# A change to a kernel

A Trainium2 kernel in raw Bass. Each change is traced through the code before it is run; then its result is given, and at the end why.

## The inputs

From the reference program:

~~~python
D_MODEL = 1024
BATCH = 1
SEQ = 256
DEPTH = 2
DEC_BATCH = 8
DEC_SEQ = 1
PAST_LEN = 2048
PAGE_SIZE = 128
A_HEADS = 6
A_NOPE = 64
A_ROPE = 32
A_VDIM = 64
Q_LORA = 256
KV_LORA = 128
ATTN_QBLOCK = 128
B_HEADS = 6
B_HDIM = 64
DIL_PATTERNS = ((128, 1), (512, 4), (2048, 16))
B_MAX_WINDOW = 2048
C_CH = 256
C_WIDTH = 31
A_WIDTH = A_HEADS * A_VDIM
B_WIDTH = B_HEADS * B_HDIM
MIX_WIDTH = A_WIDTH + B_WIDTH + C_CH
IN_COLS = Q_LORA + KV_LORA + A_ROPE + 3 * B_WIDTH + 2 * C_CH
PEER_HEADS = 8
N_KEYS = 128
N_EXPERTS = N_KEYS * N_KEYS
PEER_KDIM = 256
PEER_TOPK = 16
PEER_BLOCK = 128
ROPE_THETA = 10000.0
EPS = 1e-6
NEG_INF = -1e30
kernel_name = "hymba_mla_dilated_conformer_peer_step"
~~~

The reference program's inputs, by name, type and shape:

~~~text
x_prompt: float32 [1, 256, 1024]
x_sample: float32 [8, 1, 1024]
cache_kv_latent: float32 [2, 160, 128, 128]
cache_k_rope: float32 [2, 160, 128, 32]
state_win_k: float32 [2, 8, 2048, 6, 64]
state_win_v: float32 [2, 8, 2048, 6, 64]
state_conv: float32 [2, 8, 30, 256]
page_table: int32 [8, 16]
norm_mix: float32 [2, 1024]
w_in: float32 [2, 1024, 2080]
q_norm: float32 [2, 256]
w_uq: float32 [2, 256, 576]
kv_norm: float32 [2, 128]
w_ukv: float32 [2, 128, 768]
conv_w: float32 [2, 31, 256]
conv_b: float32 [2, 256]
conv_ln_g: float32 [2, 256]
conv_ln_b: float32 [2, 256]
w_out: float32 [2, 1024, 1024]
norm_ffn: float32 [2, 1024]
peer_wq: float32 [2, 1024, 2048]
peer_subkeys: float32 [2, 8, 2, 128, 128]
peer_u: float32 [2, 16384, 1024]
peer_v: float32 [2, 16384, 1024]
norm_final: float32 [1024]
~~~

## The kernel

This version passes the check below. Parts that the changes do not touch are left out, as marked.

~~~python
from contextlib import ExitStack
import numpy as np
import concourse.bass as bass
from concourse import mybir
F32 = mybir.dt.float32
F32R = mybir.dt.float32r
I32 = mybir.dt.int32
U32 = mybir.dt.uint32
ALU = mybir.AluOpType
ACT = mybir.ActivationFunctionType
AX = mybir.AxisListType.X
P = 128
D = 1024
KD = D // P
SEQ, NB = 256, 8
T = SEQ + NB
TOK = [(0, 128), (128, 128), (256, 8)]
DEPTH = 2
PAST, PAGE = 2048, 128
NPG = PAST // PAGE
NH = 6
HP = NH // 2
NOPE, ROPE, LAT = 64, 32, 128
HD = 64
QL = 256
CW, CC = 31, 256
CQ, CKV, KR, QB, KB, VB, GA, GB = 0, 256, 384, 416, 800, 1184, 1568, 1824
ZC = 2080
ZCH = [(0, 416), (416, 384), (800, 384), (1184, 384), (1568, 512)]
UQ = NH * (NOPE + ROPE)
SA, SB = float((NOPE + ROPE) ** -0.5), float(HD ** -0.5)
PH, NK, TOPK = 8, 128, 16
NSUB = 2 * PH
EPS = 1e-6
NEG = -1e30
DIL = (1, 4, 16)
UN = 4
JH = NK // 2
GG = 4
NGRP = SEQ // GG
EXP_TILE = (21, 49, 31)
SLOT_TILE = {0: 28, 1: 57}
PT_TILE, PR_TILE = 39, 41
PAST_STEP = (0, 1, 2, 3, 5, 6, 8, 9)
WINDOW_STEP = (8, 9, 10)
PART_STEP = 11
V_HALF = NK // UN // 2 + 1
HB_TILE, GZ_TILE, GY_TILE, STEP = 1, 6, 44, 4
XO = ((0, 1, 2), (2, 0, 1))
# ... lines 50 to 103 left out
JOBS = job_plan()
NUM = {name: n for n, (name, _) in enumerate(JOBS)}
LATE = {("slot", 0): 6, ("pT",): 7, ("pr",): 6, ("slot", 1): 7, ("hB", 0): 4, ("hB", 1): 5, ("gy",): 6}
BANK = [LATE.get(name, n % 8) for n, (name, _) in enumerate(JOBS)]
PRIOR = [max([m for m in range(n) if BANK[m] == BANK[n]], default=None) for n in range(len(JOBS))]
READ = {}
for _n, (_name, _who) in enumerate(JOBS):
    READ[_name] = (_who, sum(w == _who for _, w in JOBS[:_n + 1]))
def program(nc, A, C, outs):
    (y_p, y_s, lat_p, kr_p, wk_p, wv_p, cv_p, lat_s, kr_s, wk_s, wv_s, cv_s) = outs
    with ExitStack() as ctx:
        def sb(name, shape, dt=F32):
            return ctx.enter_context(nc.sbuf_tensor(name, shape, dt))
        layer_sems = []
        def sem(name):
            s = ctx.enter_context(nc.semaphore(name))
            layer_sems.append(s)
            return s
        now = [0]
        def pair(name):
            return [ctx.enter_context(nc.semaphore(f"{name}{i}")) for i in range(DEPTH)]
        X = sb("X", [P, 3, D])
        ident = sb("ident", [P, P])
        iota = sb("iota", [P, P])
# ... lines 128 to 149 left out
        BIG = SEQ * P
        TAIL = 968
        big = sb("big", [P, BIG + TAIL])
        O_HT, O_HP, O_SLOT = 8192, 8192 + KD * T, 8192 + KD * T + 4096
        with nc.sbuf_tensor("region", [P, O_SLOT + 3 * T], F32) as region:
            pass
        hT = region[:, O_HT:O_HT + KD * T].rearrange("p (k t) -> p k t", k=KD)
# ... lines 157 to 173 left out
        G = big[:, 0:BIG].rearrange("p (q t j) -> p q t j", q=2, j=JH)
        at = [0]
        def cut(n):
            a = at[0]
            at[0] += n
            assert at[0] <= BIG + TAIL, at[0]
            return big[:, a:a + n]
# ... lines 181 to 183 left out
        W_AT = at[0]
# ... lines 185 to 189 left out
        qbT = qkT[:, 0:HP * T].rearrange("p (g t) -> p g t", g=HP)
# ... lines 191 to 221 left out
        yt = z[:, :, 0:CC]
# ... lines 223 to 293 left out
        ps = ctx.enter_context(nc.psum_tensor("ps", [P, 8, 512], F32))
# ... lines 295 to 299 left out
        w_ld = [[ctx.enter_context(nc.semaphore(f"weights_{n}{i}")) for n in ("even", "odd")] for i in range(DEPTH)]
        w_first = [[ctx.enter_context(nc.semaphore(f"first_weights{n}_{i}")) for n in range(2)] for i in range(DEPTH)]
# ... lines 302 to 351 left out
        row_ld = [[ctx.enter_context(nc.semaphore(f"u_or_v_loaded{k}_{i}")) for k in range(UN)] for i in range(DEPTH)]
# ... lines 353 to 372 left out
        f_gld = ctx.enter_context(nc.semaphore("final_gain_loaded"))
        store = ctx.enter_context(nc.semaphore("store"))
        past_ld = ctx.enter_context(nc.semaphore("past_loaded"))
        pastb_ld = ctx.enter_context(nc.semaphore("past_second_half_loaded"))
        pastr_ld = ctx.enter_context(nc.semaphore("past_second_half_rope_loaded"))
        erow_u_ld = [ctx.enter_context(nc.semaphore(f"u_rows_gathered{b}")) for b in range(NB)]
        erow_v_ld = [ctx.enter_context(nc.semaphore(f"v_rows_gathered{b}")) for b in range(NB)]
        rows_ready = ctx.enter_context(nc.semaphore("past_rows_ready"))
        scp_ld = ctx.enter_context(nc.semaphore("sample_scores_spread"))
        tq_ld = ctx.enter_context(nc.semaphore("sample_tops_paired"))
        past_asked = ctx.enter_context(nc.semaphore("past_asked"))
        consts_ld = ctx.enter_context(nc.semaphore("consts_loaded"))
        identR_set = ctx.enter_context(nc.semaphore("identity_r_set"))
        hsel_set = ctx.enter_context(nc.semaphore("head_selector_set"))
        ones_set = ctx.enter_context(nc.semaphore("ones_set"))
        pool_done = ctx.enter_context(nc.semaphore("gpsimd_at_layer_end"))
        cleared = ctx.enter_context(nc.semaphore("layer_cleared"))
        begun = ctx.enter_context(nc.semaphore("layer_begun"))
        x_ready = ctx.enter_context(nc.semaphore("first_rows_final"))
        f_out, f_y = (ctx.enter_context(nc.semaphore(n)) for n in
                                     ("final_stored", "final_y"))
        moved = {"V": moved_v, "A": moved_a}
        def wait_moved(eng, *name):
            who, n = READ[name]
            eng.wait_ge(moved[who][now[0]], n)
        def bank(*name):
            return ps[:, BANK[NUM[name]]]
        def arrive(eng, *name):
            eng.wait_ge(product[now[0]], NUM[name] + 1)
            return bank(*name)
        def layer_begin(eng, l):
            now[0] = l
            if l:
                eng.wait_ge(cleared, l)
                eng.nop().then_inc(begun, 1)
        def L(name, l):
            a = A[name][bass.ds(l, 1)]
            names = " ".join("abcdef"[:len(a.shape) - 1])
            return a.rearrange(f"o {names} -> (o {names.split(' ')[0]}) {' '.join(names.split(' ')[1:])}")
        def O(ap, l):
            a = ap[bass.ds(l, 1)]
            names = "abcdef"[:len(a.shape) - 1]
            return a.rearrange(f"o {' '.join(names)} -> (o {names[0]}) {' '.join(names[1:])}")
        WCH = ([("w_in", c0, n) for c0, n in ZCH] + [("w_out", 512 * c, 512) for c in range(2)]
               + [("peer_wq", 512 * c, 512) for c in range(4)])
        W_LAST = [NUM["z", c, 2] + 1 for c in range(5)] + [NUM["xo", c, XO[c][2]] + 1 for c in range(2)]
        W_LAST += [NUM["pq", 4 * c + 3] + 1 for c in range(4)]
        def wview(n):
            k = WCH[n][2]
            at_n = wslot[n % 2] if n >= 2 else big[:, W_AT + n * 3328:W_AT + n * 3328 + 3328]
            return at_n[:, 0:KD * k].rearrange("p (k c) -> p k c", k=KD)
        block = ctx.enter_context(nc.Block())
        @block.sync
        def _(sp):
            sp.dma_start(ident[:, :], C["ident"]).then_inc(consts_ld, 16)
            sp.dma_start(iota[:, :], C["iota"]).then_inc(consts_ld, 16)
            sp.dma_start(rope[:, :, :], C["rope"]).then_inc(consts_ld, 16)
            sp.dma_start(sub[:, :], C["sub"]).then_inc(consts_ld, 16)
# ... lines 431 to 439 left out
            for l in range(DEPTH):
                now[0] = l
                def load_w(n):
                    if n in (5, 6):
                        sp.wait_ge(product[now[0]], NUM["ol", 2 * n - 5] + 1)
                    elif n >= 4:
                        sp.wait_ge(product[now[0]], W_LAST[n - 2])
                    name, c0, k = WCH[n]
                    src = L(name, l).rearrange("(k p) c -> p k c", p=P)[:, :, c0:c0 + k]
                    sp.dma_start(wview(n), src).then_inc(w_ld[now[0]][n % 2], 16)
                def window_rows(name, b, d):
                    lo = PAST - 128 * d
                    rows = L(name, l)[b, lo:PAST, :, :]
                    return rows.rearrange("(k r) h c -> k r (h c)", r=d)[:, 0, :]
                def load_gain(m):
                    with nc.allow_non_contiguous_dma(reason="per-channel gains, a few KB"):
                        sp.dma_start(g_mix, L("norm_mix", m).rearrange("(k p) -> p k", p=P)).then_inc(gm_ld[m], 16)
                def load_first(m, i):
                    n, k = i // KD, i % KD
                    name, c0, cols = WCH[n]
                    sp.dma_start(wview(n)[:, k, :], L(name, m)[P * k:P * k + P, c0:c0 + cols]).then_inc(w_first[m][n], 16)
# ... lines 461 to 486 left out
                def load_kw(b):
                    if b >= 1:
                        wait_moved(sp, "qbc", b - 1)
                    for i, d in enumerate(DIL):
                        sp.dma_start(kw[:, i, :], window_rows("state_win_k", b, d)).then_inc(kw_ld, 16)
                def load_vw(b):
                    if b >= 2:
                        sp.wait_ge(product[now[0]], NUM["ol", (1152 * (b - 1) - 1) // 2048] + 1)
                    for i, d in enumerate(DIL):
                        sp.dma_start(vw_of[b][:, i, :], window_rows("state_win_v", b, d)).then_inc(vw_ld[b], 16)
# ... lines 497 to 523 left out
                def load_row(src, j, k):
                    sp.dma_start(rows_t[k], src[:, bass.ds(j, 1), :].rearrange("i o d -> i (o d)")).then_inc(row_ld[now[0]][k], 16)
# ... lines 526 to 541 left out
                with sp.Fori(0, NB - 1) as b:
                    u_tiles(b, False)
                u_tiles(NB - 1, True)
                def v_tiles(it):
                    for k in range(UN):
                        sp.wait_ge(v_low[now[0]], it * (2 * UN) + (2 * k + 2))
                        load_row(v_l, it * UN + (k + UN), k)
# ... lines 549 to 587 left out
                def load_past(b, name, done):
                    row = bass.IndirectOffsetOnAxis(ap=pidx[:, b:b + 1].bitcast(U32), axis=0)
                    dst = past_of[b] if name == "cache_kv_latent" else pastr[:, b % 4]
                    pool.indirect_dma_start(dst.rearrange("p g c -> p (g c)"), None,
                                            A[name].rearrange("l n (s t) c -> (l n s) (t c)", s=8), row).then_inc(done, 16)
# ... lines 593 to 595 left out
                def put(dst, src):
                    pool.dma_start(dst, src).then_inc(store, 16)
                    n_st[0] += 16
                def put_tokens(prompt, sample, col, n, rows=2):
                    for t in range(2):
                        put(O(prompt, l)[0, 128 * t:128 * t + 128], z[:, t, col:col + n])
                    put(sample, z[0:NB, 2, col:col + n])
# ... lines 603 to 639 left out
                def gather(name, b, done):
                    row = bass.IndirectOffsetOnAxis(ap=eidx[:, b:b + 1].bitcast(U32), axis=0)
                    pool.indirect_dma_start(gath[b % 2], None, A[name].rearrange("l e d -> (l e) d"), row).then_inc(done, 16)
# ... lines 643 to 649 left out
                    if b < 2:
                        pool.wait_ge(gz_ready[now[0]], NB - 1 + b)
                    else:
                        pool.wait_ge(gy_used[now[0]], b // 2)
                    gather("peer_v", b, erow_v_ld[b])
                pool.nop().then_inc(pool_done, 1)
        @block.tensor
        def _(pe):
            def begin(*name):
                n = NUM[name]
                if PRIOR[n] is not None:
                    wait_moved(pe, *JOBS[PRIOR[n]][0])
                return ps[:, BANK[n]]
            def turn(*name, parts):
                o = begin(*name)
                for src, rows, cols, c0 in parts:
                    mm = pe.transpose(o[0:cols, c0:c0 + rows], src, ident[0:rows, 0:rows])
                mm.then_inc(product[now[0]], 1)
            def dense(name, parts, n_out, cols, conv=False, each=None):
                o = begin(*name)
                for i, (lhs, rhs) in enumerate(parts):
                    if each:
                        wait_moved(pe, each, i)
                    if conv and i == 2 * HP:
                        wait_moved(pe, "ycT", 1)
                    mm = pe.matmul(o[0:n_out, 0:cols], lhs, rhs, start=(i == 0), stop=(i == len(parts) - 1))
                mm.then_inc(product[now[0]], 1)
            def dense_few(name, parts, n_out, cols):
                o = begin(*name)
                sub = cols // 4
                for i, (lhs, rhs) in enumerate(parts):
                    for g in range(4):
                        mm = pe.matmul(o[32 * g:32 * g + n_out, sub * g:sub * g + sub], lhs, rhs[:, sub * g:sub * g + sub],
                                       start=(i == 0), stop=(i == len(parts) - 1), skip_group_check=True)
                mm.then_inc(product[now[0]], 1)
            def tokens(src, c0, n=128):
                return [(src[0:m, t, c0:c0 + n], m, n, t0) for t, (t0, m) in enumerate(TOK)]
            pe.wait_ge(consts_ld, 16 * 24)
            pe.wait_ge(ones_set, 1)
            pe.wait_ge(identR_set, 1)
            for l in range(DEPTH):
                layer_begin(pe, l)
                pe.wait_ge(hn_ready, 3)
                for k in range(KD):
                    turn("hT", k, parts=tokens(hn, k * 128))
                for c, (c0, n) in enumerate(ZCH):
                    if c < 2:
                        pe.wait_ge(w_first[l][c], 16 * KD)
                    else:
                        pe.wait_ge(w_ld[now[0]][c % 2], 16 * (c // 2))
                    for t, (t0, m) in enumerate(TOK):
                        parts = [(hT[:, k, t0:t0 + m], wview(c)[:, k, :]) for k in range(KD)]
                        if t < 2:
                            dense(("z", c, t), parts, m, n, each="hT" if c == 0 and t == 0 else None)
                        else:
                            dense_few(("z", c, t), parts, m, n)
                pe.wait_ge(lat_ready, 1)
                for k in range(2):
                    turn("cqT", k, parts=tokens(z, CQ + 128 * k))
                pe.wait_ge(lat_ready, 3)
                turn("ckvT", parts=tokens(z, CKV))
                turn("krT", parts=[(krr[0:m, t, :, :].rearrange("p r c -> p (r c)"), m, 128, t0) for t, (t0, m) in enumerate(TOK)])
                pe.wait_ge(uq_ld, 48)
                turn("ukT", parts=[(wuk[:, 128 * g:128 * g + 128], 128, 128, g * 128) for g in range(HP)])
                wait_moved(pe, "cqT", 1)
                for t, (t0, m) in enumerate(TOK):
                    for n in range(2):
                        dense(("q", t, n), [(cqT[:, k, t0:t0 + m], wuq[:, k, n * 288:(n + 1) * 288]) for k in range(2)], m, 288)
                pe.wait_ge(qk_ready, 1)
                for g in range(HP):
                    turn("qbT", g, parts=tokens(z, QB + 128 * g))
                for g in range(HP):
                    turn("kbT", g, parts=tokens(z, KB + 128 * g))
                pe.wait_ge(q_ready, 1)
                for g in range(HP):
                    turn("qnT", g, parts=tokens(q, 128 * g))
                for g, hs in enumerate((4, 2)):
                    turn("qrT", g, parts=tokens(q, NH * NOPE + 128 * g, 32 * hs))
                turn("qrS", parts=[(qrr[0:NB, h, :, :].rearrange("p r c -> p (r c)"), NB, 128, h * NB)
                                   for h in range(NH)])
                wait_moved(pe, "qnT", HP - 1)
                for h in range(NH):
                    r0 = 64 * (h % 2)
                    dense(("qlT", h), [(ukT[r0:r0 + 64, h // 2, :], qnT[r0:r0 + 64, h // 2, :])], 128, T)
                for t in range(2):
                    dense(("va", t), [(ckvT[:, 128 * t:128 * t + 128], wuv)], 128, 384)
                pe.wait_ge(conv_ld, 32)
# ... lines 737 to 741 left out
                    turn("gT", c, parts=tokens(z, GA + 128 * c))
                wait_moved(pe, "qlT", NH - 1)
                wait_moved(pe, "va", 1)
                def scores(u):
                    o = begin("S", u)
                    h = u % NH
                    for i, c0 in ((0, 0), (1, 128)):
                        K = 128 * (i + 1)
                        qs = slice(128 * i, 128 * i + 128)
                        if u < NH:
                            r0 = 32 * (h % 4)
                            pe.matmul(o[:, c0:c0 + K], qlT[:, h, qs], ckvT[:, 0:K], start=True, stop=False)
                            mm = pe.matmul(o[:, c0:c0 + K], qrT[r0:r0 + 32, h // 4, qs], krT[r0:r0 + 32, 0:K], start=False, stop=True)
                        else:
                            r0 = 64 * (h % 2)
                            mm = pe.matmul(o[:, c0:c0 + K], qbT[r0:r0 + 64, h // 2, qs], kbT[r0:r0 + 64, h // 2, 0:K], start=True, stop=True)
                    mm.then_inc(product[now[0]], 1)
                def turn_probs(u):
                    if u < NH:
                        pe.wait_ge(exp_ready, u + 1)
                    else:
                        pe.wait_ge(cnt_ready, u - NH + 1)
                    turn("PT", u, parts=[(prob[:, u % 2, 128 * i:128 * i + 128], 128, 128, 128 * i) for i in range(3)])
                def mix_values(u):
                    wait_moved(pe, "PT", u)
                    o = begin("O", u)
                    v = [va[:, t, 64 * u:64 * u + 64] if u < NH else z[:, t, VB + 64 * (u - NH):VB + 64 * (u - NH) + 64] for t in range(2)]
                    pt = probT[:, u % 2, :]
                    pe.matmul(o[:, 0:64], pt[:, 0:128], v[0], start=True, stop=True)
                    pe.matmul(o[:, 64:128], pt[:, 128:256], v[0], start=True, stop=False)
                    pe.matmul(o[:, 64:128], pt[:, 256:384], v[1], start=False, stop=True).then_inc(product[now[0]], 1)
                def turn_past(b):
                    if b == 0:
                        pe.wait_ge(past_ld, l * (16 * NB) + 16 * NB)
                    if b == 4:
                        pe.wait_ge(pastb_ld, l * (16 * 4) + 16 * 4)
                    for g in range(4):
                        turn("cT", b, g, parts=[(past_of[b][:, 4 * g + i, :], 128, 128, 128 * i) for i in range(4)])
                    if b == 4:
                        pe.wait_ge(pastr_ld, l * (16 * 4) + 16 * 4)
                    turn("rT", b, parts=[(pastr[:, b % 4, 4 * g:4 * g + 4, :].rearrange("p g c -> p (g c)"), 128, 128, 128 * g) for g in range(4)])
                def score_past(b):
                    wait_moved(pe, "rT", b)
                    o = begin("SC", b)
                    for g in range(4):
                        pe.matmul(o[32 * g:32 * g + 32, :], qlS[:, b, :], cT[:, g, :], start=True, stop=False, skip_group_check=True)
                    for i in range(4):
                        for g in range(4):
                            mm = pe.matmul(o[32 * g:32 * g + NH, 128 * i:128 * i + 128], qrB[:, b, i, :], rT[:, g, :],
                                           start=False, stop=True, skip_group_check=True)
                    mm.then_inc(product[now[0]], 1)
                def turn_past_probs(b):
                    pe.wait_ge(lexp_ready, b + 1)
                    turn("PP", b, parts=[(Pm[:, 128 * i:128 * i + 128], 128, 128, 128 * i) for i in range(4)])
                def mix_past(b):
                    wait_moved(pe, "PP", b)
                    o = begin("ol", b)
                    for i in range(4):
                        for g in range(4):
                            mm = pe.matmul(o[32 * g:32 * g + 32, 0:LAT], PPs[:, b % 2, i, 32 * g:32 * g + 32], past_of[b][:, 4 * g + i, :],
                                           start=(i == 0), stop=(i == 3), skip_group_check=True)
                    mm.then_inc(product[now[0]], 1)
                def mix_window(n):
                    o = begin("ow", n)
                    pe.matmul(o[:, 0:386], zer, z[0:NB, 2, QB:QB + 386], start=True, stop=False, skip_group_check=True)
                    for d in range(4):
                        rows = NB if d == 3 else P
                        for g in range(4):
# ... lines 810 to 812 left out
                            val = z[0:NB, 2, VB:VB + 384] if d == 3 else vw_of[b][:, d, :]
                            pe.matmul(o[32 * g:32 * g + NH, 0:384], STw[0:rows, b, d, :], val, start=False, stop=False, skip_group_check=True)
                        for g in range(4):
                            mm = pe.matmul(o[32 * g:32 * g + NH, 384:386], STw[0:rows, 4 * n + g, d, :], ones[0:rows, 0:2],
                                           start=False, stop=(d == 3), skip_group_check=True)
                    mm.then_inc(product[now[0]], 1)
                pe.wait_ge(spread_set, 1)
                o = begin("ext")
                pe.matmul(o[0:NB, 0:48], ckvT[:, SEQ:T], qlS[:, :, 0:NH], start=True, stop=False)
                pe.matmul(o[0:NB, 0:48], krT[0:32, SEQ:T], qrB[0:32, :, 0, :], start=False, stop=True).then_inc(product[now[0]], 1)
                for s in range(2 * NH + 2):
                    if s < 2 * NH:
# ... lines 825 to 831 left out
                    if s < NB:
                        dense(("qbc", s), [(ident[0:NB, s:s + 1].to_broadcast([NB, P]), z[0:NB, 2, QB:QB + 384])], 128, 384)
                    if s >= 2:
                        mix_values(s - 2)
# ... lines 836 to 851 left out
                    if s == WINDOW_STEP[2] + 2:
                        wait_moved(pe, "ow", 1)
                        o = begin("owT")
                        for h in range(NH):
                            r0 = 64 * (h % 2)
                            for n, src in enumerate((owS, owS2)):
                                c0 = NB * (h // 2) + 4 * n
                                mm = pe.matmul(o[r0:r0 + 64, c0:c0 + 4], src[:, 64 * h:64 * h + 64],
                                               ident.rearrange("p (g h) -> p h g", g=4)[:, h, :], start=True, stop=True, skip_group_check=True)
                        mm.then_inc(product[now[0]], 1)
                        pe.wait_ge(wout_ready, 1)
                        turn("wT", parts=[(ein[:, 0:4, :].rearrange("p g h -> p (g h)"), NB, 128, 0)])
                    if s == WINDOW_STEP[2] + 3:
                        pe.wait_ge(wsel_ready, 1)
                        wait_moved(pe, "ol", NB - 1)
                        o = begin("olT")
                        pe.matmul(o[:, 0:48], z[0:NB, 2, CKV:CKV + LAT], wnew.rearrange("p b h -> p (b h)"), start=True, stop=False, skip_group_check=True)
                        for b in range(NB):
                            mm = pe.matmul(o[:, NH * b:NH * b + NH], olr[:, b, :], wsel[:, b, :], start=False, stop=True, skip_group_check=True)
                        mm.then_inc(product[now[0]], 1)
                wait_moved(pe, "O", 2 * NH - 1)
                for g in range(2 * HP):
                    turn("mT", g, parts=[(oAB[:, t, 128 * g:128 * g + 128], 128, 128, 128 * t) for t in range(2)])
                wait_moved(pe, "olT")
                o = begin("os")
                for h in range(NH):
                    r0 = 64 * (h % 2)
                    mm = pe.matmul(o[r0:r0 + 64, NB * (h // 2):NB * (h // 2) + NB], wuv[:, HD * h:HD * h + HD], olT[:, :, h],
                                   start=True, stop=True, skip_group_check=True)
                mm.then_inc(product[now[0]], 1)
                pe.wait_ge(y_ready, 1)
                for t, (t0, m) in enumerate(TOK):
                    turn("yt", t, parts=[(yT[:, c, t0:t0 + m], 128, m, 128 * c) for c in range(2)])
                pe.wait_ge(ln_ready, 3)
                for c in range(2):
                    turn("ycT", c, parts=tokens(yt, 128 * c))
                wait_moved(pe, "mT", 5)
                wait_moved(pe, "os")
                for c in range(2):
                    pe.wait_ge(w_ld[now[0]][(5 + c) % 2], 16 * ((5 + c) // 2))
                    for t in XO[c]:
                        t0, m = TOK[t]
                        parts = [(mixT[:, k, t0:t0 + m], wview(5 + c)[:, k, :]) for k in range(KD)]
                        if t < 2:
                            dense(("xo", c, t), parts, m, 512, conv=(c == 0 and t == 0))
                        else:
                            dense_few(("xo", c, t), parts, m, 512)
                pe.wait_ge(hn_ready, 6)
                for k in range(KD):
                    turn("fT", k, parts=tokens(hf, k * 128))
                pe.wait_ge(sk_ld, 16 * NSUB)
                for g in range(4):
                    turn("skT", g, parts=[(sk[:, 4 * g + i, :], 128, 128, 128 * i) for i in range(4)])
                for g in range(5):
                    if g < 4:
                        w = 7 + g
                        pe.wait_ge(w_ld[now[0]][w % 2], 16 * (w // 2))
                        for n in range(4 * g, 4 * g + 4):
                            dense(("pq", n), [(wview(w)[:, k, 128 * (n % 4):128 * (n % 4) + 128], hT[:, k, :]) for k in range(KD)], 128, T,
                                  each="fT" if n == 0 else None)
                    if g:
                        wait_moved(pe, "pq", 4 * g - 1)
                        for t in (2, 0, 1):
                            t0, m = TOK[t]
                            o = begin("s", t, g - 1)
                            for i in range(4):
                                n = 4 * g - 4 + i
                                mm = pe.matmul(o[0:m, 128 * i:128 * i + 128], pqT[:, n, t0:t0 + m], skT[:, n, :], start=True, stop=True)
                            mm.then_inc(product[now[0]], 1)
                def slots(t):
                    m = TOK[t][1]
                    turn("slot", t, parts=[(sel[0:m, t, s, :], m, 128, 128 * s) for s in range(3)])
                def turn_u(j):
                    pe.wait_ge(row_ld[now[0]][j % UN], 16 * (j // UN + 1))
                    for half in range(2):
                        if j >= 2:
                            pe.wait_ge(uT_low, 2 * (j - 2) + half + 1)
                        for i in range(4):
                            c = 4 * half + i
                            u0 = 1024 * (j % UN) + 128 * c
                            mm = pe.transpose(ps[:, 2 * (j % 2) + half, 128 * i:128 * i + 128].bitcast(F32R), rows_r[:, u0:u0 + 128], identR[:, :])
                        mm.then_inc(turned, 1)
                def z_of(j):
                    if j >= 2:
                        pe.wait_ge(gelu_done, j - 1)
                    for half in range(2):
                        pe.wait_ge(uT_low, 2 * j + half + 1)
                        for c in range(4 * half, 4 * half + 4):
                            for n, (a, b) in enumerate(((0, 0), (0, 1), (1, 0))):
                                mm = pe.matmul(ps[:, 4 + j % 2, 0:SEQ], uT[j % 2][a][:, 128 * c:128 * c + 128], hp[b][:, c, :],
                                               start=(c == 0 and n == 0), stop=(c == KD - 1 and n == 2))
                    mm.then_inc(z_prod, 1)
                def gates(g):
                    pe.wait_ge(hotA_ready, g + 1)
                    pe.wait_ge(hotB_ready, g + 1)
                    pe.wait_ge(hotC_ready, g + 1)
                    if g >= 2:
                        pe.wait_ge(g_used, g - 1)
                        pe.wait_ge(g_moved, g - 1)
                    for k in range(GG):
                        mm = pe.matmul(ps[:, 6 + g % 2, 128 * k:128 * k + 128], hotA[g % 2][:, k, :], hotB[g % 2][:, k, :], start=True, stop=True)
                    mm.then_inc(g_prod, 1)
                wait_moved(pe, "s", 1, 3)
# ... lines 955 to 976 left out
                def y_of(j):
                    pe.wait_ge(w_ready[now[0]], j + 1)
                    for half in range(2):
                        pe.wait_ge(v_low[now[0]], 2 * j + half + 1)
                        for t in range(2):
                            for n, (a, b) in enumerate(((0, 0), (0, 1), (1, 0))):
                                mm = pe.matmul(ps[:, 2 * half + t, :], wp[j % UN][a][:, 128 * t:128 * t + 128],
                                               vp[j % 2][b][:, 512 * half:512 * half + 512], start=(j == 0 and n == 0),
                                               stop=(j == NK - 1 and n == 2), skip_group_check=True)
                        mm.then_inc(y_prod[now[0]], 1)
                pe.wait_ge(uT_low, 2 * NK)
                for j in range(NK):
                    y_of(j)
                    if j == HB_TILE:
# ... lines 991 to 993 left out
                        for half in range(2):
                            o = begin("hB", half)
                            for i in range(4):
                                mm = pe.matmul(o[:, 128 * i:128 * i + 128], hSx[:, 4 * half + i, :, :].rearrange("p b i -> p (b i)"),
                                               ident[:, :], start=True, stop=True)
                            mm.then_inc(product[now[0]], 1)
                    b = (j - GY_TILE) // STEP
                    if 0 <= b < NB and b % 2 and j == GY_TILE + STEP * b:
                        if b == 1:
                            pe.wait_ge(coef_ready[now[0]], NB)
                            o_y = begin("gy")
                        pe.wait_ge(erow_v_ld[b - 1], l * 16 + 16)
                        pe.wait_ge(erow_v_ld[b], l * 16 + 16)
                        for half in range(2):
                            for i in range(2):
                                g = 2 * half + i
                                mm = pe.matmul(o_y[32 * g:32 * g + NB, 0:512], coef[:, b - 1 + i, :], gath[i][:, 512 * half:512 * half + 512],
                                               start=(b == 1), stop=(b == NB - 1), skip_group_check=True)
                        mm.then_inc(product[now[0]] if b == NB - 1 else gy_used[now[0]], 1)
                pe.wait_ge(product[now[0]], len(JOBS))
        @block.scalar
        def _(act):
            def read(*name):
                who, n = READ[name]
                seen[0] += 1
                assert who == "A" and n == seen[0], name
                return arrive(act, *name)
# ... lines 1021 to 1023 left out
            for l in range(DEPTH):
                layer_begin(act, l)
                seen[0] = 0
                def first_norm(dst, n):
                    act.wait_ge(x_ready, 2 * l + n)
                    act.activation(dst[:, 0, :], X[:, 0, :], ACT.Square, scale=float(D ** -0.5), accum_out=stat[:, 0:1]).then_inc(sqa_ready, 1)
                    act.wait_ge(sqa_ready, n)
                    act.activation(stat[:, 0:1], stat[:, 0:1], ACT.Sqrt, bias=stat[:, 12:13]).then_inc(std_ready, 1)
                def roots(k, cols):
                    act.wait_ge(sq_ready, k[0])
                    act.activation(stat[:, cols], stat[:, cols], ACT.Sqrt).then_inc(std_ready, 1)
# ... lines 1035 to 1037 left out
                for k in range(1, KD, 2):
                    o = read("hT", k)
                    act.activation(hT[:, k, :], o[:, 0:T], ACT.Copy, scale=g_mix[:, k:k + 1]).then_inc(moved_a[now[0]], 1)
                act.wait_ge(small_ld, 16 * 9)
                act.wait_ge(pad_set, 2)
# ... lines 1043 to 1097 left out
                for s in range(2 * NH + 2):
# ... lines 1099 to 1114 left out
                    if 1 <= s <= 2 * NH:
                        o = read("PT", s - 1)
                        act.copy(probT[:, (s - 1) % 2, :], o[:, 0:384]).then_inc(moved_a[now[0]], 1)
                    if s - 1 in PAST_STEP:
# ... lines 1119 to 1149 left out
                for t, (t0, m) in enumerate(TOK):
                    o = read("yt", t)
                    act.copy(yt[0:m, t, :], o[0:m, 0:CC]).then_inc(moved_a[now[0]], 1)
                roots((4,), slice(9, 12))
                for c in range(2):
# ... lines 1155 to 1164 left out
                for k in range(1, KD, 2):
                    o = read("fT", k)
                    act.activation(hT[:, k, :], o[:, 0:T], ACT.Copy, scale=g_ffn[:, k:k + 1]).then_inc(moved_a[now[0]], 1)
                for g in range(4):
                    o = read("skT", g)
                    act.copy(skT[:, 4 * g:4 * g + 4, :].rearrange("p n c -> p (n c)"), o[:, 0:512]).then_inc(moved_a[now[0]], 1)
                wait_moved(act, "fT", KD - 2)
                wait_moved(act, "fT", KD - 1)
                act.copy(hS, hT[:, :, SEQ:T])
                act.copy(hp[0], hT[:, :, 0:SEQ]).then_inc(h_high, 1)
                for g in range(5):
                    if g < 4:
# ... lines 1177 to 1184 left out
                def slots(t):
                    t0, m = TOK[t]
                    o = read("slot", t)
                    act.copy(slotT[:, :, t0:t0 + m], o[:, 0:384].rearrange("p (s c) -> p s c", s=3)[:, :, 0:m]).then_inc(moved_a[now[0]], 1)
                def turned_high(j):
                    for half in range(2):
                        act.wait_ge(turned, 2 * j + half + 1)
                        act.copy(uT[j % 2][0][:, 512 * half:512 * half + 512], ps[:, 2 * (j % 2) + half, :]).then_inc(uT_high, 1)
                def onehots(g):
                    if g >= 1:
                        act.wait_ge(hotC_ready, g)
                    for k in range(2):
                        act.activation(hotB[g % 2][:, 2 + k, :], iota[:, :], ACT.Abs, bias=slotT[:, 1, GG * g + 2 + k:GG * g + 3 + k], scale=-1.0).then_inc(dist_ready, 1)
                    for k in range(2):
                        tk = slice(GG * g + 2 + k, GG * g + 3 + k)
                        act.wait_ge(dist_ready, 2 * g + k + 2)
                        e = act.activation(hotB[g % 2][:, 2 + k, :], hotB[g % 2][:, 2 + k, :], ACT.Relu, bias=slotT[:, 2, tk], scale=nw[:, tk])
                    e.then_inc(hotC_ready, 1)
# ... lines 1203 to 1241 left out
                def v_parts(j):
                    act.wait_ge(row_ld[now[0]][j % UN], 16 * (NK // UN + j // UN + 1))
                    for half in range(2):
                        if j >= 2:
                            act.wait_ge(y_prod[now[0]], 2 * (j - 2) + half + 1)
                        h = slice(512 * half, 512 * half + 512)
                        act.copy(vp[j % 2][0][:, h], rows_t[j % UN][:, h]).then_inc(v_high[now[0]], 1)
                def w_parts(j):
                    if j >= UN:
                        act.wait_ge(y_prod[now[0]], 2 * (j - UN) + 2)
                    act.copy(wp[j % UN][0], G[:, j // JH, :, j % JH]).then_inc(w_high[now[0]], 1)
# ... lines 1253 to 1278 left out
        def _(dve):
            steps, seen, last_tap = [0], [0], [0, 0]
            def step(ins):
                steps[0] += 1
                ins.then_inc(vstep[now[0]], 1)
                return steps[0]
            def settle():
                dve.wait_ge(vstep[now[0]], steps[0])
            def read(*name):
                who, n = READ[name]
                seen[0] += 1
                assert who == "V" and n == seen[0], name
                return arrive(dve, *name)
            def square(dst, t):
                m = TOK[t][1]
                dve.tensor_tensor_reduce(dst[0:m, t, :], X[0:m, t, :], X[0:m, t, :], 1.0 / D, EPS, ALU.mult, ALU.add,
                                         stat[0:m, t:t + 1]).then_inc(sq_ready, 1)
            def rotate(x1, x2, cos, sin, ta, tb):
                step(dve.tensor_tensor(ta, x1, sin, ALU.mult))
                step(dve.tensor_tensor(tb, x2, sin, ALU.mult))
                settle()
                step(dve.tensor_tensor(x1, x1, cos, ALU.mult))
                step(dve.tensor_tensor(x2, x2, cos, ALU.mult))
                settle()
                step(dve.tensor_tensor(x1, x1, tb, ALU.subtract))
                return dve.tensor_tensor(x2, x2, ta, ALU.add)
# ... lines 1305 to 1307 left out
            dve.memset(stat[:, 12:13], EPS).then_inc(x_ready, 1)
            dve.tensor_copy(identR[:, :], ident[:, :]).then_inc(identR_set, 1)
            dve.tensor_reduce(hsel[:, 0:32], ident.rearrange("p (g h) -> p h g", g=4), AX, ALU.add).then_inc(hsel_set, 1)
            dve.wait_ge(hsel_set, 1)
            dve.tensor_reduce(hsel[:, 32:33], hsel[:, NH:32], AX, ALU.add)
            dve.tensor_scalar(pidx[:, :], pages[:, :], 8.0, sub[:, 0:1], ALU.mult, ALU.add).then_inc(rows_ready, 1)
            for l in range(DEPTH):
# ... lines 1315 to 1329 left out
                def plain(dst, t):
                    m = TOK[t][1]
                    dve.tensor_scalar(dst[0:m, t, :], X[0:m, t, :], stat[0:m, t:t + 1], None, ALU.mult).then_inc(hn_ready, 1)
                norm(hn, 1, 1, plain)
                dve.wait_ge(gm_ld[now[0]], 16)
                for k in range(0, KD, 2):
                    o = read("hT", k)
                    dve.tensor_scalar(hT[:, k, :], o[:, 0:T], g_mix[:, k:k + 1], None, ALU.mult).then_inc(moved_v[now[0]], 1)
                dve.wait_ge(small_ld, 16 * 9)
                wait_moved(dve, "z", 0, 2)
# ... lines 1340 to 1357 left out
                def cut3(a, n):
                    return a[:, 0:3 * n].rearrange("p (t c) -> p t c", t=3)
# ... lines 1360 to 1382 left out
                for g in range(HP):
                    o = read("qbT", g)
                    dve.tensor_copy(qbT[:, g, :], o[:, 0:T]).then_inc(moved_v[now[0]], 1)
                for g in range(HP):
                    o = read("kbT", g)
# ... lines 1388 to 1406 left out
                def tap(n):
                    j, c = n // 2, n % 2
                    y, x, w = yT[:, c, 0:SEQ], gT[:, c, j:j + SEQ], cwT[:, c, j:j + 1]
                    if j == 0:
                        last_tap[c] = step(dve.tensor_scalar(y, x, w, g_cb[:, c:c + 1], ALU.mult, ALU.add))
                    else:
                        dve.wait_ge(vstep[now[0]], last_tap[c])
                        last_tap[c] = step(dve.scalar_tensor_tensor(y, x, w, y, ALU.mult, ALU.add))
                def past_max(b):
                    o = arrive(dve, "SC", b)
                    step(dve.tensor_reduce(mxs[:, b:b + 1], o[:, 0:512], AX, ALU.max))
                    settle()
                    dve.tensor_scalar(nms[:, b:b + 1], mxs[:, b:b + 1], -SA, None, ALU.mult).then_inc(nms_ready, 1)
                def window_scores(b):
                    o = read("qbc", b)
                    dve.wait_ge(kw_ld, 48 * (b + 1))
                    step(dve.tensor_tensor(kprod, kw[:, 0:2, :], o[:, 0:384].unsqueeze(1).to_broadcast([P, 2, 384]), ALU.mult))
                    dve.tensor_tensor(kpr2, kw[:, 2, :], o[:, 0:384], ALU.mult).then_inc(moved_v[now[0]], 1)
                    settle()
                    step(dve.tensor_reduce(STw[:, b, 0:2, :], kprod.rearrange("p d (h c) -> p d h c", h=NH), AX, ALU.add))
                    wait_moved(dve, "qbc", b)
                    step(dve.tensor_reduce(STw[:, b, 2, :], kpr2.rearrange("p (h c) -> p h c", h=NH), AX, ALU.add))
                    settle()
                def window_new():
                    step(dve.tensor_tensor(kprod[0:NB, 0, :], z[0:NB, 2, QB:QB + 384], z[0:NB, 2, KB:KB + 384], ALU.mult))
                    settle()
                    step(dve.tensor_reduce(kprod[0:NB, 1, 0:NH], kprod[0:NB, 0, :].rearrange("p (h c) -> p h c", h=NH), AX, ALU.add))
                    step(dve.tensor_scalar(kpr2[0:NB, 0:NB], ident[0:NB, 0:NB], -1.0, -NEG, ALU.add, ALU.mult))
                    settle()
                    step(dve.tensor_tensor(STw[0:NB, :, 3, :], kprod[0:NB, 1, 0:NH].unsqueeze(1).to_broadcast([NB, NB, NH]),
                                           kpr2[0:NB, 0:NB].unsqueeze(2).to_broadcast([NB, NB, NH]), ALU.add))
                    settle()
                    dve.tensor_reduce(smx.rearrange("p (b h) -> p b h", b=NB), STw.rearrange("p b g h -> p b h g"), AX, ALU.max).then_inc(smx_ready, 1)
                def window_diag():
                    o = read("mx")
                    dve.tensor_reduce(smc[0:48, 0:1], o[0:48, 0:128], AX, ALU.max).then_inc(moved_v[now[0]], 1)
                    wait_moved(dve, "mx")
                    dve.tensor_scalar(sdg[0:48, :], ident[0:48, 0:48], smc[0:48, 0:1], None, ALU.mult).then_inc(sdg_ready, 1)
                def window_less_max():
                    o = read("mb")
                    for b in range(NB):
                        e = dve.tensor_tensor(STw[:, b, :, :], STw[:, b, :, :], o[:, NH * b:NH * b + NH].unsqueeze(1).to_broadcast([P, 4, NH]), ALU.subtract)
                        if b < NB - 1:
                            step(e)
                    e.then_inc(moved_v[now[0]], 1)
                def window_probs():
                    dve.wait_ge(sexp_ready, 1)
                    new = STw[:, :, 3, :]
                    dve.tensor_scalar(new, new, float(len(DIL)), None, ALU.mult).then_inc(stw_ready, 1)
# ... lines 1456 to 1480 left out
                def window_sums(n):
                    o = arrive(dve, "ow", n)
                    step(dve.tensor_tensor(rdw[:, n:n + 1], o[:, 384:385], hsel[:, 32:33], ALU.add))
                    settle()
                    dve.reciprocal(rdw[:, n:n + 1], rdw[:, n:n + 1]).then_inc(wden_ready, 1)
                def window_out():
                    o = read("owT")
                    dve.tensor_copy(mixT[:, 3:6, SEQ:T], o[:, 0:24].rearrange("p (g b) -> p g b", g=3)).then_inc(moved_v[now[0]], 1)
                def part_weights():
                    o = read("wT")
                    dve.tensor_tensor(wsel, hsel[:, 0:NH].unsqueeze(1).to_broadcast([P, NB, NH]),
                                      o[:, 0:NB].unsqueeze(2).to_broadcast([P, NB, NH]), ALU.mult).then_inc(moved_v[now[0]], 1)
                    wait_moved(dve, "wT")
                    dve.nop().then_inc(wsel_ready, 1)
                o = read("ext")
                dve.tensor_tensor(extT, o[0:NB, 0:48].rearrange("p (b h) -> p b h", b=NB),
                                  ident[0:NB, 0:NB].unsqueeze(2).to_broadcast([NB, NB, NH]), ALU.mult).then_inc(moved_v[now[0]], 1)
                wait_moved(dve, "ext")
                step(dve.tensor_reduce(snew, extT.rearrange("p b h -> p h b"), AX, ALU.add))
# ... lines 1500 to 1571 left out
                for t, (t0, m) in enumerate(TOK):
                    wait_moved(dve, "yt", t)
                    step(dve.bn_stats(bnst[0:m, t, 0:6], yt[0:m, t, :]))
                    settle()
# ... lines 1576 to 1586 left out
                for c in range(2):
# ... lines 1588 to 1591 left out
                    dve.tensor_tensor(mixT[:, 6 + c, :], ycs[:, 2, :], ycs[:, c, :], ALU.mult).then_inc(moved_v[now[0]], 1)
                    wait_moved(dve, "ycT", c)
                for c in range(2):
                    for t in XO[c]:
# ... lines 1596 to 1610 left out
                for k in range(0, KD, 2):
                    o = read("fT", k)
                    dve.tensor_scalar(hT[:, k, :], o[:, 0:T], g_ffn[:, k:k + 1], None, ALU.mult).then_inc(moved_v[now[0]], 1)
                def top16(*rows):
                    done = [steps[0]] * len(rows)
                    def each(op):
                        for i, r in enumerate(rows):
                            dve.wait_ge(vstep[now[0]], done[i])
                            done[i] = step(op(*r))
# ... lines 1620 to 1653 left out
                def first(t, g):
                    wait_moved(dve, "s", t, g)
                    return top16(*[(top[:, t, i, :], topi[:, t, i, :].bitcast(U32), sc[:, t, i, :]) for i in range(4 * g, 4 * g + 4)])
# ... lines 1657 to 1713 left out
                for g in range(3):
# ... lines 1715 to 1717 left out
                    if g == 0:
                        dve.wait_ge(h_high, 1)
                        dve.tensor_tensor(hp[1], hT[:, :, 0:SEQ], hp[0], ALU.subtract).then_inc(h_low, 1)
                def turned_low(j):
                    for half in range(2):
                        h = slice(512 * half, 512 * half + 512)
                        dve.wait_ge(uT_high, 2 * j + half + 1)
                        dve.tensor_tensor(uT[j % 2][1][:, h], ps[:, 2 * (j % 2) + half, :], uT[j % 2][0][:, h], ALU.subtract).then_inc(uT_low, 1)
                def onehots(g):
                    if g == 0:
                        wait_moved(dve, "slot", 1)
                    if g >= 2:
                        dve.wait_ge(g_prod, g - 1)
                    ta = slotT[:, 0, GG * g:GG * g + GG].unsqueeze(2).to_broadcast([P, GG, P])
                    dve.tensor_tensor(hotA[g % 2], iota[:, :].unsqueeze(1).to_broadcast([P, GG, P]), ta, ALU.is_equal).then_inc(hotA_ready, 1)
                    for k in range(2):
                        tk = slice(GG * g + k, GG * g + k + 1)
                        e = dve.tensor_scalar(hotB[g % 2][:, k, :], iota[:, :], slotT[:, 1, tk], slotT[:, 2, tk], ALU.is_equal, ALU.mult)
                    e.then_inc(hotB_ready, 1)
                def gate_rows(g):
                    dve.wait_ge(g_prod, g + 1)
                    dve.wait_ge(gelu_done, JH + g + 1)
                    if g < NGRP - 1:
                        dve.wait_ge(g_moved, g + 1)
                    o = ps[:, 6 + g % 2, :].rearrange("p (a b) -> p a b", a=GG)
                    a = G[:, 0, GG * g:GG * g + GG, :]
                    dve.tensor_tensor(a, a, o[:, :, 0:JH], ALU.mult)
                    a = G[:, 1, GG * g:GG * g + GG, 0:g + 1]
                    dve.tensor_tensor(a, a, o[:, :, JH:JH + g + 1], ALU.mult).then_inc(g_used, 1)
# ... lines 1747 to 1750 left out
                for j in range(NK):
# ... lines 1752 to 1763 left out
                    if j == PT_TILE:
                        dve.tensor_copy(rsel.rearrange("p (b k) -> p b k", b=NB),
                                        ident[0:TOPK, 0:TOPK].unsqueeze(1).to_broadcast([TOPK, NB, TOPK])).then_inc(rsel_set, 1)
                    if j == PR_TILE:
                        o = read("pr")
# ... lines 1769 to 1780 left out
                def v_low_part(j):
                    for half in range(2):
                        h = slice(512 * half, 512 * half + 512)
                        dve.wait_ge(v_high[now[0]], 2 * j + half + 1)
                        dve.tensor_tensor(vp[j % 2][1][:, h], rows_t[j % UN][:, h], vp[j % 2][0][:, h], ALU.subtract).then_inc(v_low[now[0]], 1)
                def w_low_part(j):
                    dve.wait_ge(w_high[now[0]], j + 1)
                    dve.tensor_tensor(wp[j % UN][1], G[:, j // JH, :, j % JH], wp[j % UN][0], ALU.subtract).then_inc(w_ready[now[0]], 1)
# ... lines 1789 to 1829 left out
                    def gained(dst, t):
                        m = TOK[t][1]
                        dve.scalar_tensor_tensor(dst[0:m, t, :], X[0:m, t, :], stat[0:m, t:t + 1], gfin[0:m, :], ALU.mult, ALU.mult).then_inc(f_y, 1)
                    dve.wait_ge(f_gld, 16)
                    norm(fin, 3, 7, gained)
def constants():
# ... lines 1836 to 1850 left out
    return {
        "ident": np.eye(P, dtype=f),
        "iota": np.tile(np.arange(P, dtype=f), (P, 1)),
# ... lines 1854 to 1858 left out
_OUTS = [(1, SEQ, D), (NB, 1, D), (DEPTH, 1, SEQ, LAT), (DEPTH, 1, SEQ, ROPE), (DEPTH, 1, SEQ, NH, HD), (DEPTH, 1, SEQ, NH, HD),
         (DEPTH, 1, CW - 1, CC), (DEPTH, NB, 1, LAT), (DEPTH, NB, 1, ROPE), (DEPTH, NB, PAST, NH, HD), (DEPTH, NB, PAST, NH, HD),
         (DEPTH, NB, CW - 1, CC)]
def kernel(**inputs):
# ... lines 1863 to 1866 left out
    for name, a in inputs.items():
        a = np.ascontiguousarray(a)
        arrays[f"in_{name}"] = a
        A[name] = nc.dram_tensor(f"in_{name}", a.shape, mybir.dt.from_np(a.dtype), kind="ExternalInput").ap()
    for name, a in constants().items():
        arrays[f"const_{name}"] = a
        C[name] = nc.dram_tensor(f"const_{name}", a.shape, F32, kind="ExternalInput").ap()
    outs = [nc.dram_tensor(f"out_{i}", s, F32, kind="ExternalOutput").ap() for i, s in enumerate(_OUTS)]
# ... lines 1875 to 1878 left out
~~~

## The check

Each version is built for the chip and then run in the instruction-level simulator with its race detector on. The run must end, and the outputs must be finite and agree with the reference within bounds. A version can fail by a data race, a semaphore race, a deadlock, NaN or inf, wrong values, a read of memory that it has not written, or a refusal by the build. The simulator fills memory that was never written with NaN and refuses most reads of bytes that still belong to an earlier tile.

## Change 1, to the kernel above

~~~diff
--- before.py
+++ after.py
@@ -665,6 +665,10 @@
                 for src, rows, cols, c0 in parts:
                     mm = pe.transpose(o[0:cols, c0:c0 + rows], src, ident[0:rows, 0:rows])
                 mm.then_inc(product[now[0]], 1)
+            def keep_busy(name, n):
+                o = begin(*name)
+                for i in range(n):
+                    pe.matmul(o[:, 0:512].rearrange("p (a b) -> p a b", a=4), ident[:, :], iota[:, :].unsqueeze(1).to_broadcast([P, 4, P]), start=True, stop=True)
             def dense(name, parts, n_out, cols, conv=False, each=None):
                 o = begin(*name)
                 for i, (lhs, rhs) in enumerate(parts):
@@ -689,6 +693,8 @@
             pe.wait_ge(identR_set, 1)
             for l in range(DEPTH):
                 layer_begin(pe, l)
+                if l:
+                    keep_busy(("hT", 0), 5)
                 pe.wait_ge(hn_ready, 3)
                 for k in range(KD):
                     turn("hT", k, parts=tokens(hn, k * 128))
@@ -715,6 +721,7 @@
                 for t, (t0, m) in enumerate(TOK):
                     for n in range(2):
                         dense(("q", t, n), [(cqT[:, k, t0:t0 + m], wuq[:, k, n * 288:(n + 1) * 288]) for k in range(2)], m, 288)
+                keep_busy(("qbT", 0), 2)
                 pe.wait_ge(qk_ready, 1)
                 for g in range(HP):
                     turn("qbT", g, parts=tokens(z, QB + 128 * g))
@@ -757,6 +764,8 @@
                             mm = pe.matmul(o[:, c0:c0 + K], qbT[r0:r0 + 64, h // 2, qs], kbT[r0:r0 + 64, h // 2, 0:K], start=True, stop=True)
                     mm.then_inc(product[now[0]], 1)
                 def turn_probs(u):
+                    if u >= 5:
+                        keep_busy(("PT", u), 2)
                     if u < NH:
                         pe.wait_ge(exp_ready, u + 1)
                     else:
@@ -879,9 +888,11 @@
                     mm = pe.matmul(o[r0:r0 + 64, NB * (h // 2):NB * (h // 2) + NB], wuv[:, HD * h:HD * h + HD], olT[:, :, h],
                                    start=True, stop=True, skip_group_check=True)
                 mm.then_inc(product[now[0]], 1)
+                keep_busy(("yt", 0), 2)
                 pe.wait_ge(y_ready, 1)
                 for t, (t0, m) in enumerate(TOK):
                     turn("yt", t, parts=[(yT[:, c, t0:t0 + m], 128, m, 128 * c) for c in range(2)])
+                keep_busy(("ycT", 0), 3)
                 pe.wait_ge(ln_ready, 3)
                 for c in range(2):
                     turn("ycT", c, parts=tokens(yt, 128 * c))
@@ -896,6 +907,7 @@
                             dense(("xo", c, t), parts, m, 512, conv=(c == 0 and t == 0))
                         else:
                             dense_few(("xo", c, t), parts, m, 512)
+                keep_busy(("fT", 0), 5)
                 pe.wait_ge(hn_ready, 6)
                 for k in range(KD):
                     turn("fT", k, parts=tokens(hf, k * 128))
~~~

### Trace

1. The diff by hunk.
   - (a) New helper `keep_busy(name, n)`: `begin(*name)`, then n matmuls into all 512 columns of that job's bank, with operands `ident` and `iota`. No increment.
   - (b) Layer 1 only: five into the bank of `("hT", 0)`, after `layer_begin`, before `hn_ready`.
   - (c) Two into `("qbT", 0)`, before `qk_ready`.
   - (d) Two into `("PT", u)` for u = 5..11, before `exp_ready` or `cnt_ready`.
   - (e) Two into `("yt", 0)`, three into `("ycT", 0)`.
   - (f) Five into `("fT", 0)`, before `hn_ready` 6.

2. Helper operands. `ident` is [128,128] fp32. `iota` is [128,128] repeated over four blocks with step 0, so 512 moving columns. The output is 128 partitions × 512 fp32 = 2 KiB, one bank. The Trainium skill's PSUM page allows 512 fp32 per matmul, and only one bank. Both sources are loaded before `pe.wait_ge(consts_ld, 16 * 24)`, and the printed later uses only read them. Legal and initialised.

3. Do the missing increments disturb `product`? `arrive` waits for `NUM[name] + 1`; only the real `turn` increments. The dummies add none, so job counts stay aligned.

4. Sites (c), (e), (f): can a dummy overwrite unread results? For `fT` 0, `begin` executes `wait_moved(pe, *JOBS[PRIOR[n]][0])`, so the bank's preceding job has been moved out. The real `turn` follows with no other PE job between, repeats that wait, and overwrites the columns its reader uses. `job_plan` is hidden, so the predecessor's name is not known, but the wait names it whatever it is.

5. Site (d), trips u = 5, 8, 11. The helper waits on the same predecessor that `turn("PT", u)` needs anyway, and PE issues nothing else between. Moving that wait ahead of `exp_ready` (6 for u = 5) or `cnt_ready` (3 for u = 8, 6 for u = 11) could only deadlock if the predecessor's reader needed that very transpose; the old `turn` would then have stuck too. Accumulation bits: dummies and transposes are issued in PE order, and the PSUM page says matmuls complete in program order, so WAW is ordered.

6. Site (b). `for c, (name, _)` style numbering gives `BANK = n % 8`, with `LATE` naming no `hT`. If `("hT", 0)` is job 0, it has bank 0 and `PRIOR` None; that `hT` leads the list is suggested by PE order, since `job_plan` is not printed. Any `PRIOR` job would in any case be in the current layer's numbering. So what protects bank 0 in layer 1?

7. Last writers of bank 0 in layer 0: `y_of(j)` writes `ps[:, 2 * half + t, :]`, so half 0, t = 0 is bank 0, through j = 127. These sums must be read out after the final `y_prod[0]` increments (up to 256). The readout lies in omitted lines, but `gained` and the following layer use `X`, so it must happen there. `y` is not a job name with a moved count in `begin`'s path.

8. PE's route from `y_of(127)` to the dummy: `pe.wait_ge(product[now[0]], len(JOBS))`, whose last `gy` increment falls at j = 44 + 28 = 72; then `eng.wait_ge(cleared, 1)`; a nop; then `begin`. Formerly the next gate was `pe.wait_ge(hn_ready, 3)`, which follows normalisation of `X`, hence the y readout. The new matmuls precede it.

9. Could `cleared` already include the y readout? The clear itself is not printed. Evidence on its position: the semaphores of the V stage (`y_prod`, `v_high`, `v_low`, `w_high`, `w_ready`, `row_ld`, `product`) are all indexed by layer, which is needed only if clearing happens while that stage still runs. Also ACT in layer 1 waits `x_ready` ≥ 2·1 + 1 = 3 after its own `layer_begin`, a non-layer semaphore named `first_rows_final`. That wait would be idle if `cleared` already followed the finished rows. So clearing appears to precede the `X` update.

10. Consequence: PE can write bank 0 with `start=True` while the y sums there are still being read. The PSUM page says a TensorE write and another engine's access to one bank and quadrant together raise a collision, with no arbitration. Ordering from `hn_ready` arrives too late for the five dummies.

11. Weighing. Sites (c) to (f) are closed by `begin`'s moved wait. Site (b) has no printed wait on the y readout, and the layer-indexed semaphores indicate that `cleared` gives none. Were the clear placed after the readout, the version would pass; that is the remaining doubt. The detector would meet an unordered PSUM access before any value comparison. The forecast is a data race on bank 0 at the start of layer 1.

Verdict before the run: it fails with a data race (chance of passing: 30 in 100).

### Result

The version failed with a data race.

~~~text
PsumBankConflict: PSUM bank conflict (core 0): DVE READ(ps) and the earlier PE WRITE(ps) both use PSUM bank 0, partitions 0-31, and nothing orders them: the earlier instruction is PE instruction #7335 and engine DVE is only synchronized with PE instructions through #7324.
Prior Instruction I-10729 :  PE Matmult out=[dt.float32@ps_set:[[4096, 128], [1, 512]]] in=[dt.float32@iota_set:[[128, 128], [0, 4], [1, 128]], dt.float32@ident_set:[[128, 128], [1, 128]]] start_tensor_calc=True stop_tensor_calc=True tile_size=(128, 128) tile_position=(0, 0) 
Current Instruction I-29065 : DVE TensorTensor wait:S[expert_outputs0]>=255 out=[dt.float32@X_set:[[3072, 128], [1, 512]]] in=[dt.float32@X_set:[[3072, 128], [1, 512]], dt.float32@ps_set:[[4096, 128], [1, 512]]] op=AluOpType.add  update:S[vector_step0]++1
~~~

## Trying a fix

Steps 7 to 10 found it: the earlier write is PE #7335, a dummy in bank 0; DVE's read adds that bank into `X` after `expert_outputs0` reaches 255, synchronized only through PE #7324. A repair needs a bank outside `y_of`'s 0 to 3; `("hT", 7)` names bank 7.

~~~diff
--- before.py
+++ after.py
@@ -695,5 +695,5 @@
                 layer_begin(pe, l)
                 if l:
-                    keep_busy(("hT", 0), 5)
+                    keep_busy(("hT", 7), 5)
                 pe.wait_ge(hn_ready, 3)
                 for k in range(KD):
~~~

PE order makes `("hT", 7)` job 7, bank 7, without a predecessor. The last printed use there is `gates(63)`, read by `gate_rows(63)`; the final `w_ready` wait likely orders that read before PE's layer end. The late `hB` and `gy` jobs hold banks 4 to 6. No count changes. The risk is a left-out reader of bank 7. The other sites already ran in layer 0, so passing is likely. Chance of passing: 90 in 100.

The patched version passed the check.

The run confirms that moving the layer-1 dummies to the bank of `("hT", 7)` removes the conflict, with all sites kept. It cures the fault in the simulator; the patched version was not run on a chip. All five matmuls still precede `hn_ready`, so nothing of the change is given up. Job 7 and the order behind `gates(63)` rest partly on the left-out `job_plan` and layer-end lines. The run does not prove each dummy site alone. A bank outside 0 to 3 is one repair and not the only one: the dummies could stay in bank 0 behind a wait that covers DVE's read of the y sums.

## Why change 1 failed

An added PE write must be ordered after the earlier reads of its PSUM bank, in the same partition quadrants, by another engine; an order that already exists is enough. The message reports the conflict by bank and partitions, and the PSUM page gives the rule for the chip. Before the change, `pe.wait_ge(hn_ready, 3)` protected bank 0 at the start of layer 1: normalisation comes after the y sums are added into `X`.

A chip could be harmed, depending on timing: the PSUM page says a TensorE write and a VectorE read of one bank and quadrant together raise `PSUM_COLLISION` with wrong data, and a dummy landing earlier overwrites the sums (not run).

The trace in hindsight. The forecast was right, for the right cause; steps 7, 8 and 10 decided it. The result settles step 6's doubt about `hT` 0 (bank 0) and step 9's inference that `cleared` does not cover the readout; both rested on left-out lines.

Step 7's count holds: 256 increments in all, and the reader of bank 0 needs 255. Step 8's j = 44 + 28 = 72 holds, though `len(JOBS)` also counts `hB`, earlier.

Step 6 misquotes the numbering line, which does not bear on the forecast: the code has `for n, (name, _) in enumerate(JOBS)`, not `for c, (name, _)`. Steps 4 and 5 closed the other sites by `begin`'s `wait_moved`; the patched version keeps those sites and agrees.

To carry over. When a PE write is added before an existing wait, check which earlier accesses of its PSUM bank by other engines that wait was ordering, above all banks used by index outside the job table, which `begin` does not track.
